# A change to a kernel

A Trainium2 kernel in raw Bass. Each change is traced through the code before it is run; then its result is given, and at the end why.

## The inputs

From the reference program:

~~~python
D_MODEL = 1024
BATCH = 1
SEQ = 1024
DEPTH = 2
DEC_BATCH = 8
DEC_SEQ = 8
PAST_LEN = 2048
PAGE_SIZE = 128
N_A = DEPTH // 2
N_B = DEPTH - N_A
D_RNN = D_MODEL
N_LRU_BLOCKS = 4
LRU_BW = D_RNN // N_LRU_BLOCKS
CONV_W = 4
C_GATE = 8.0
N_HEADS = 16
N_KV_HEADS = 4
HEAD_DIM = 64
GROUP = N_HEADS // N_KV_HEADS
WINDOW = 128
ATTN_BLOCK = WINDOW
N_BUCKETS = 32
MAX_DISTANCE = 128
D_FF = 3 * D_MODEL
FFN_CONV_W = 3
EPS = 1e-6
NEG_INF = -1e30
kernel_name = "yoco_rglru_swa_sink_convffn_step"
~~~

The reference program's inputs, by name, type and shape:

~~~text
x_prompt: float32 [1, 1024, 1024]
x_sample: float32 [8, 8, 1024]
state_lru_h: float32 [1, 8, 1024]
state_lru_conv: float32 [1, 8, 3, 1024]
state_ffn_conv: float32 [2, 8, 2, 3072]
cache_k_win: float32 [8, 128, 4, 64]
cache_v_win: float32 [8, 128, 4, 64]
a_norm: float32 [1, 1024]
a_w_in: float32 [1, 1024, 2048]
a_conv_w: float32 [1, 4, 1024]
a_conv_b: float32 [1, 1024]
a_gate_r_w: float32 [1, 4, 256, 256]
a_gate_r_b: float32 [1, 1024]
a_gate_i_w: float32 [1, 4, 256, 256]
a_gate_i_b: float32 [1, 1024]
a_lambda: float32 [1, 1024]
a_w_out: float32 [1, 1024, 1024]
kv_norm: float32 [1024]
w_kv: float32 [1024, 512]
b_kv: float32 [512]
k_norm: float32 [64]
b_norm: float32 [1, 1024]
w_q: float32 [1, 1024, 1024]
b_q: float32 [1, 1024]
q_norm: float32 [1, 64]
sinks: float32 [1, 16]
w_o: float32 [1, 1024, 1024]
b_o: float32 [1, 1024]
rel_bias: float32 [32, 16]
f_norm: float32 [2, 1024]
f_w_up: float32 [2, 1024, 6144]
f_conv_w: float32 [2, 3, 3072]
f_conv_b: float32 [2, 3072]
f_w_down: float32 [2, 3072, 1024]
~~~

## The kernel

This version passes the check below. Parts that the changes do not touch are left out, as marked.

~~~python
from contextlib import ExitStack
import numpy as np
import concourse.bass as bass
from concourse import mybir
P = 128
F32 = mybir.dt.float32
F32R = mybir.dt.float32r
ACT = mybir.ActivationFunctionType
ALU = mybir.AluOpType
AX_X = mybir.AxisListType.X
ds = bass.ds
D = 1024
SEQ = 1024
DEC_B = 8
DEC_T = 8
NS = DEC_B * DEC_T
T = SEQ + NS
KD = D // P
LRU_BLOCKS = 4
CONV_W = 4
D_FF = 3 * D
FT = D_FF // P
FFN_W = 3
HEADS = 16
KV_HEADS = 4
HD = 64
WIN = 128
# ... lines 28 to 34 left out
CHUNKS = [(0, 384), (384, 384), (768, 320)]
FB = 6
NFB = FT // FB
# ... lines 38 to 41 left out
N_KV = N_F0 + NFB * (FB + KD // 2)
N_Q = N_KV + 2
# ... lines 44 to 46 left out
(C_ANORM, C_CONVW, C_CONVB, C_RB, C_IB, C_LAM, C_KVN, C_BN, C_FN, C_BO, C_BQ, C_BKV, C_SCONV, C_SH) = \
    (0, 1, 5, 6, 7, 8, 9, 10, 11, 13, 14, 15, 16, 40)
NPROW = 48
# ... lines 50 to 52 left out
TB = (T + P - 1) // P
# ... lines 54 to 60 left out
class Tally:
    def __init__(self, eng, sem):
        self.eng, self.sem, self.at = eng, sem, 0
    def mark(self, ins):
        ins.then_inc(self.sem, 1)
        self.at = self.at + 1
    def settle(self):
        self.eng.wait_ge(self.sem, self.at)
def wait(eng, sem, value):
    if not isinstance(value, int) or value > 0:
        eng.wait_ge(sem, value)
def build(nc, A):
    with ExitStack() as ctx:
        def sem(name):
            return ctx.enter_context(nc.semaphore(name))
        base = (nc.sbuf_base + 63) // 64 * 64
        top = [base]
        def at(name, shape, dt, offset):
            return nc.alloc_sbuf_tensor_at(name, shape, dt, offset=offset)
        def take(name, shape, dt):
            offset = top[0]
            top[0] += (int(np.prod(shape[1:])) * 4 + 31) // 32 * 32
            return at(name, shape, dt, offset)
# ... lines 84 to 89 left out
        reg_b = top[0]
# ... lines 91 to 95 left out
        convin = take("convin", [P, 1120], F32)
        y = take("y", [P, T], F32)
        rstd = take("rstd", [P, T], F32)
        t1 = take("t1", [P, T], F32)
        t2 = take("t2", [P, T], F32)
        pcol = take("pcol", [P, KD, NPROW + 4], F32)
# ... lines 102 to 104 left out
        ident = take("ident", [P, P], F32)
        ones = take("ones", [P, P], F32)
        blockones = take("blockones", [P, P], F32)
        epst = take("epst", [P, 1], F32)
        hst = take("hst", [P, 2, 2 * TB], F32)
        qkn = take("qkn", [P, 2], F32)
# ... lines 111 to 116 stand in the diff
        assert top[0] <= nc.sbuf_usable_end, top[0]
        def split_of(big):
            return ([big[:, k, :] for k in range(FB)] + [sc4[:, k, :] for k in range(2)],
                    [big[:, FB + k, :] for k in range(FB)] + [sc4[:, 2 + k, :] for k in range(2)])
        split_a, split_b = split_of(sa), split_of(sb)
        z = at("z", [P, KD, T], F32, reg_b)
        xchi = at("xchi", [P, 2, T], F32R, reg_b + KD * T * 4)
        xclo = at("xclo", [P, 2, T], F32R, reg_b + (KD + 2) * T * 4)
        xcf = at("xcf", [P, 4, T], F32, reg_b + KD * T * 4)
# ... lines 126 to 131 stand in the diff
        vt = at("vt", [P, NB, 256], F32, reg_v)
        bias = at("bias", [P, HEADS, 2 * WIN], F32, reg_x)
        ck = at("ck", [P, DEC_B, 256], F32, reg_x + HEADS * 2 * WIN * 4)
        vp = at("vp", [P, NB - 1, 256], F32, reg_x + HEADS * 2 * WIN * 4)
        kct = at("kct", [P, 2, DEC_B * WIN], F32, reg_x + HEADS * 2 * WIN * 4 + DEC_B * 256 * 4)
# ... lines 137 to 155 left out
        ps = ctx.enter_context(nc.psum_tensor("ps", [P, 8, 512], F32))
        raw_ready = [sem(f"raw_ready{s}") for s in range(2)]
        hi_ready = [sem(f"hi_ready{s}") for s in range(2)]
        lo_ready = [sem(f"lo_ready{s}") for s in range(2)]
        bank_ready = [sem(f"bank_ready{b}") for b in range(6)]
        bank_free = [sem(f"bank_free{b}") for b in range(6)]
        rows_in = [sem(f"rows_in{i}") for i in range(9)]
# ... lines 163 to 169 stand in the diff
        dve_seq = sem("dve_seq")
        pool_seq = sem("pool_seq")
        sq_done = sem("sq_done")
        sq_added = sem("sq_added")
        stat_ready = sem("stat_ready")
        stat_sqrt = sem("stat_sqrt")
        xn_mult = sem("xn_mult")
        xn_hi = sem("xn_hi")
        xn_lo = sem("xn_lo")
        xn_lo_pool = sem("xn_lo_pool")
# ... lines 180 to 255 left out
        def chunk(c):
            return ds(CHUNKS[c][0], CHUNKS[c][1])
        def bank(b, c):
            return ps[:, b, 0:CHUNKS[c][1]]
# ... lines 260 to 273 left out
            return ap.rearrange("p (b c) -> p b c", c=KB)
        def requests(ap):
# ... lines 276 to 296 stand in the diff
        Z_LO_PARTS = 2 * Z_DVE
        Z_HI = 3 * (KD - 2) + 2
        Z_LO = Z_LO_PARTS + 2
        def z_split_by(c, k):
            if c < 2 and k < Z_DVE:
                return z_lo, Z_DVE * c + k + 1
# ... lines 303 to 309 stand in the diff
        def root_buffer(i):
            return rstd if i % 2 else convin
# ... lines 312 to 346 left out
        def job_out(job, bank_no):
# ... lines 348 to 354 left out
            _, tt, h = job
# ... lines 356 to 358 left out
        n_set_act, n_set_dve = (NSET + 1) // 2, NSET // 2
        GROUPS = [(0, 2), (2, 1), (3, 2), (5, 1), (6, 2), (8, 1)]
# ... lines 361 to 364 left out
        def end_out(m):
            q, g = ends[m]
            t0, nt = GROUPS[g]
# ... lines 368 to 440 left out
        def _(eng):
            def token_rows(tt):
                if tt < 8:
                    src, dst = A["x_prompt"][0, tt * P:(tt + 1) * P, :], xrows[:, tt, :]
                else:
                    src, dst = A["x_sample"].rearrange("b t d -> (b t) d"), xrows[0:NS, 8, :]
                eng.dma_start(dst, src).then_inc(rows_in[tt], 16)
# ... lines 448 to 467 left out
            def load(n, s, src, cols):
                if not isinstance(n, int):
                    n = eng.snap(eng.to_reg(n))
                    eng.wait_ge(rows_in[0], 16)
                wait(eng, lo_ready[s], n)
# ... lines 473 to 476 left out
            def gate_load(n, s, w, c):
                if not isinstance(n, int):
                    n = eng.snap(eng.to_reg(n))
                    eng.wait_ge(rows_in[0], 16)
                wait(eng, lo_ready[s], n)
# ... lines 482 to 484 left out
            def conv_loads(c):
                for s in range(2):
                    load(4 * c, s, w_cols(w_in, D + c * 256 + s * P), KD * P)
            def lru_loads(c):
                if not isinstance(c, int):
                    conv_loads(c)
                load(4 * c + 1, 0, w_cols(w_in, c * 256), KD * P)
# ... lines 492 to 503 stand in the diff
                for r, src in ((0, A["f_conv_w"][layer]), (3, A["f_conv_b"][layer:layer + 1, :]),
                               (4, A["state_ffn_conv"][layer].rearrange("b w d -> (b w) d"))):
# ... lines 506 to 626 left out
            for q in range(KD // 2):
# ... lines 628 to 635 left out
                for g in range(3):
                    t0, t1_ = 3 * g, min(3 * g + 3, 8)
# ... lines 638 to 653 left out
        def _(pe):
            pe.wait_ge(const_ready, 4)
            def set_up(first, end):
                for m in range(first, end):
                    job, bk = setup[m], SET_BANK[m]
                    before_m = [i for i in range(m) if SET_BANK[i] == bk]
                    if before_m:
                        pe.wait_ge(tr_act if before_m[-1] % 2 == 0 else tr_dve, before_m[-1] // 2 + 1)
                    if job[0] == "p":
                        pe.wait_ge(prm_in, 16 * N_PRM)
                        for i in range(4):
                            k = 4 * job[1] + i
                            last = pe.transpose(ps[:, bk, i * NPROW:(i + 1) * NPROW], prow[:, k * P:(k + 1) * P],
                                                ident[NS:NS + NPROW, NS:NS + NPROW])
                    elif job[0] == "f":
                        pe.wait_ge(frm_in, 16 * N_FRM)
                        for i in range(12):
                            k = 12 * job[1] + i
                            last = pe.transpose(ps[:, bk, i * NFROW:(i + 1) * NFROW], frow[:, k * P:(k + 1) * P],
                                                ident[0:NFROW, 0:NFROW])
                    else:
                        _, tt, h = job
                        w = P if tt < 8 else NS
                        pe.wait_ge(rows_in[tt], 16)
                        for i in range(4):
                            k = 4 * h + i
                            last = pe.transpose(ps[:, bk, i * w:(i + 1) * w], xrows[0:w, tt, k * P:(k + 1) * P],
                                                ident[0:w, 0:w])
                    last.then_inc(tr_ready, 1)
            def piece(n, s, c, nk, m, before=None, k0=0):
                wait(pe, bank_free[3 * s + c], n)
                out = bank(3 * s + c, c)
                mhi, mlo = m
                for k in range(nk):
                    if before:
                        before(c, k)
                    w = ds((k0 + k) * P, P)
                    pe.matmul(out, whi[s][:, w], mhi[k][:, chunk(c)], start=(k == 0), stop=False)
                    pe.matmul(out, whi[s][:, w], mlo[k][:, chunk(c)], start=False, stop=False)
                    last = pe.matmul(out, wlo[s][:, w], mhi[k][:, chunk(c)], start=False, stop=(k == nk - 1))
                last.then_inc(bank_ready[3 * s + c], 1)
            def unit(n, s, nk, m, before=None, stats_of=None):
                pe.wait_ge(hi_ready[s], n + 1)
                pe.wait_ge(lo_ready[s], n + 1)
# ... lines 698 to 702 left out
            def split_done(p, v=None):
                def before(c, k):
                    if (c, k) == (0, 0):
                        pe.wait_ge(xs_lo, xs_tiles(p) + FB)
                    if k == FB:
                        pe.wait_ge(xs_lo, xs_tiles(p) + FB + 2 * (c + 1))
                    if v is not None and k == 2 and c < 2:
# ... lines 710 to 768 stand in the diff
                unit(4 * c + 1, 0, KD, split_a)
                pe.wait_ge(xc_lo, 2 * c + 2)
                for m in range(2):
                    for s in (1, 0):
                        n = 4 * c + 2 - s
                        pe.wait_ge(hi_ready[s], n + 2)
                        pe.wait_ge(lo_ready[s], n + 2)
# ... lines 776 to 781 left out
            for ks in (range(KD - 2), range(KD - 2, KD)):
                for c in range(3):
                    for s in range(2):
                        if ks[0] == 0:
                            if c == 0:
                                pe.wait_ge(hi_ready[s], N_OUT + 1)
                                pe.wait_ge(lo_ready[s], N_OUT + 1)
# ... lines 789 to 817 left out
            def end_job(m):
# ... lines 819 to 828 left out
                t0, nt = GROUPS[g]
# ... lines 830 to 883 left out
            def place_free(u):
# ... lines 885 to 888 left out
                kind, i, c = turns[m - 2]
# ... lines 890 to 918 left out
            def sides(t, c):
                for kind, i, part in side_jobs(t, c):
                    place_free((kind, i, part))
                    if kind == "h":
                        head_stat(i, part)
                    elif kind == "s":
                        spread(i, part)
                    else:
                        prep_job(i)
            def kv_slots(q):
# ... lines 929 to 938 stand in the diff
                        pe.wait_ge(hi_ready[s], N_KV + 2)
                        pe.wait_ge(lo_ready[s], N_KV + 2)
# ... lines 941 to 947 stand in the diff
                                token_stat(i, part)
                    elif q == 1:
                        pe.wait_ge(hroot, 2)
                        state_job(0, 0)
                        state_job(0, 1)
# ... lines 953 to 959 stand in the diff
                pe.wait_ge(lo_ready[s], n + 1)
                for c in range(3):
                    piece(n, s, c, KD, split_b)
                    sides(t, c)
# ... lines 964 to 1118 left out
        def _(act):
            def set_up(first, end):
                for m in range(first, end, 2):
                    act.wait_ge(tr_ready, m + 1)
                    view, dst = job_out(setup[m], SET_BANK[m])
                    act.activation(dst, view, ACT.Copy).then_inc(tr_act, 1)
            def prep(n, s, cols, phase=""):
                act.wait_ge(raw_ready[s], raw_count_at(n, phase))
                wait(act, bank_ready[3 * s + 2], n)
                act.activation(whi[s][:, 0:cols], raw[s][:, 0:cols], ACT.Copy).then_inc(hi_ready[s], 1)
            def prep_gates(n, s):
                act.wait_ge(raw_ready[s], 16 * (n + 2))
                act.wait_ge(bank_ready[3 * s + 2], n)
                act.activation(whi[s][:, 0:4 * P], raw[s][:, 0:4 * P], ACT.Copy).then_inc(hi_ready[s], 2)
# ... lines 1133 to 1185 stand in the diff
                wait(act, stash_done, stashes)
                for c in range(3):
                    act.wait_ge(bank_ready[3 * s + c], n + 1)
                    lo, w = CHUNKS[c]
# ... lines 1190 to 1194 left out
            def lru_block(c, last):
# ... lines 1196 to 1213 left out
                wait(act, hlast_done, 2 * c)
                wait(act, z_ready, 2 * c)
# ... lines 1216 to 1219 left out
                for m in range(2):
                    for s, col in ((1, C_RB), (0, C_IB)):
                        n, kt = 4 * c + 2 - s + m, 2 * c + m
                        t = gate_tiles(c, m)[1 - s]
                        for ch in range(3):
# ... lines 1225 to 1227 left out
                            act.activation(t[:, chunk(ch)], bank(b, ch), ACT.Sigmoid,
                                           bias=pcol[:, ds(kt, 1), col]).then_inc(bank_free[b], 1)
# ... lines 1230 to 1400 left out
            def sides(t, c):
                for kind, i, part in side_jobs(t, c):
                    if kind == "h":
                        head_root(i, part)
                    elif kind == "p":
                        prep_out(i)
            def biased(m, s):
                act.wait_ge(bank_free[3 * s + 2], N_KV + m + 1)
                bias_s = pcol[:, 2 * m + s, C_BKV:C_BKV + 1]
                if m == 0:
                    act.activation(kf[:, s, KS:KT], kf[:, s, KS:KT], ACT.Identity, bias=bias_s).then_inc(kv_biased, 1)
                    keys = blocks(kf[:, s, 0:KS])[:, :, 1:KB]
                    act.activation(keys, keys, ACT.Identity, bias=bias_s).then_inc(kv_biased, 1)
                else:
                    v = (t1, t2)[s]
                    act.activation(v[:, :], v[:, :], ACT.Identity, bias=bias_s).then_inc(kv_biased, 1)
            act.wait_ge(strip_mm, 1)
            act.activation(strip_sb2[:, :], ps[0:HEADS, 7, 0:FV], ACT.Copy).then_inc(strip_cp, 1)
            for s in range(2):
# ... lines 1420 to 1424 left out
                act.activation(sq[:, 0:SEQ].rearrange("p (b q) -> p b q", b=NB), blocks(kf[:, s, 0:KS])[:, :, 1:KB],
                               ACT.Square).then_inc(hsq, 1)
# ... lines 1427 to 1431 left out
            def first_chunk(k):
# ... lines 1433 to 1435 left out
            def second_chunk(k):
# ... lines 1437 to 1439 left out
                elif k == 3:
                    prep(N_Q, 0, KD * P, "q")
# ... lines 1442 to 1453 stand in the diff
            def query_out(t, c):
                n, b = N_Q + t // 2, 3 * (t % 2) + c
                act.wait_ge(bank_ready[b], n + 1)
                act.activation(qz[:, t, chunk(c)], bank(b, c), ACT.Identity, bias=pcol[:, t, C_BQ:C_BQ + 1])\
                   .then_inc(bank_free[b], 1)
            def query_squares(t):
                act.wait_ge(bank_free[3 * (t % 2) + 2], N_Q + t // 2 + 1)
                if t >= 2:
                    act.wait_ge(hnorm, norms_at(t) + 1)
                act.activation(squares_of(2 + t)[:, 0:T], qz[:, t, :], ACT.Square).then_inc(hsq, 1)
# ... lines 1464 to 1509 left out
            def exps(i):
# ... lines 1511 to 1518 left out
                for j, w in enumerate(rows):
                    ins = act.activation(w, w, ACT.Exp, bias=st[:, 0, j:j + 1], scale=-1.0, accum_out=st[:, 1, j:j + 1])
# ... lines 1521 to 1547 left out
        def _(dve):
            seq = Tally(dve, dve_seq)
            dve.memset(ones[:, :], 1.0 / D).then_inc(const_ready, 1)
            dve.memset(epst[:, :], EPS).then_inc(const_ready, 1)
# ... lines 1552 to 1555 left out
            def set_up(first, end):
                for m in range(first + 1, end, 2):
                    dve.wait_ge(tr_ready, m + 1)
                    view, dst = job_out(setup[m], SET_BANK[m])
                    dve.tensor_copy(dst, view).then_inc(tr_dve, 1)
            def prep(n, s, cols):
                dve.wait_ge(hi_ready[s], n + 1)
                dve.tensor_tensor(wlo[s][:, 0:cols], raw[s][:, 0:cols], whi[s][:, 0:cols].bitcast(F32), ALU.subtract)\
                   .then_inc(lo_ready[s], 1)
            def prep_gates(n, s):
                dve.wait_ge(hi_ready[s], n + 2)
# ... lines 1567 to 1648 stand in the diff
            seq.mark(dve.reciprocal(spt[:, 0, :], spt[:, 0, :]))
            seq.settle()
            seq.mark(dve.tensor_tensor(spt[:, 0, :], spt[:, 0, :], spt[:, 1, :], ALU.mult))
            seq.settle()
            seq.mark(dve.tensor_tensor(spt[:, 1, :], spt[:, 0, :], spt[:, 0, :], ALU.mult))
# ... lines 1654 to 1670 left out
            def conv(taps, hist, w, b, hists, free_banks, n, before):
# ... lines 1672 to 1677 left out
                for i in range(taps):
                    t = taps - 1 - i
                    for o, g, m in ((yp, gp[:, t:t + SEQ], "p"), (ys, gs[:, :, t:t + DEC_T], "s")):
                        if i == 0:
                            ins = dve.tensor_scalar(o, g, w(t), b, ALU.mult, ALU.add)
                        else:
                            ins = dve.scalar_tensor_tensor(o, g, w(t), o, ALU.mult, ALU.add)
# ... lines 1685 to 1774 left out
            def added(n, i, s, c, bias_col):
# ... lines 1776 to 1778 left out
                if bias_col is None:
                    ins = dve.tensor_tensor(xt, bank(b, c), xt, ALU.add)
                else:
                    ins = dve.scalar_tensor_tensor(xt, bank(b, c), pcol[:, ds(2 * i + s, 1), bias_col], xt,
                                                   ALU.add, ALU.add)
                ins.then_inc(bank_free[b], 1)
            def residual(n, i, next_cols, bias_col=None, low=None):
                for s in range(2):
# ... lines 1787 to 1789 left out
                    if low:
                        p, gain, big = low
# ... lines 1792 to 1918 left out
            def token_inverse(i):
                dve.wait_ge(hroot, means_at(i) + 1)
                dve.reciprocal(hst[:, i % 2, :], hst[:, i % 2, :]).then_inc(hinv, 1)
            def spread_norm(i, c):
                dve.wait_ge(hspread, spreads_at(i) + c + 1)
                root = spread_out(i, c)
                if i >= 2:
                    q = qz[:, i - 2, chunk(c)]
                    dve.scalar_tensor_tensor(q, q, qkn[:, 0:1], root, ALU.mult, ALU.mult).then_inc(hnorm, 1)
# ... lines 1928 to 1933 left out
                dve.scalar_tensor_tensor(keys, keys, qkn[:, 1:2], root[:, 0:nb * WIN].rearrange("p (b q) -> p b q", b=nb),
                                         ALU.mult, ALU.mult).then_inc(hnorm, 1)
            def head_norm(i):
                root, q = root_buffer(i), qz[:, i - 2, :]
# ... lines 1938 to 1941 left out
                dve.scalar_tensor_tensor(q, q, qkn[:, 0:1], root[:, 0:T], ALU.mult, ALU.mult).then_inc(hnorm, 1)
            dve.tensor_scalar(qkn[:, 0:1], qkn[:, 0:1], SCALE, None, ALU.mult).then_inc(k_gap, 1)
# ... lines 1944 to 1948 left out
            dve.wait_ge(k_gap, 3)
            dve.wait_ge(hmean, 1)
# ... lines 1951 to 1957 stand in the diff
                for c in range(3):
                    spread_norm(i, c)
            dve.wait_ge(x_saved, 16)
            dve.wait_ge(xn_mult, 24 * 2)
            dve.wait_ge(sink_in, 16 * 17)
            dve.tensor_copy(bias[:, :, WIN - 1:WIN], sinkb[:, :].rearrange("p (h o) -> p h o", o=1)).then_inc(bias_sink, 1)
            for t in range(KD - 1):
# ... lines 1965 to 1967 left out
                if t == KD - 3:
                    dve.wait_ge(prep_cp, N_CK)
                    for a in range(2):
                        ins = dve.memset(kct[:, a, :].rearrange("p (r w) -> p r w", w=WIN)[:, :, 0:1], 0.0)
                    ins.then_inc(cache_gap, 1)
            token_inverse(KD)
            def before_exp(i):
# ... lines 1975 to 1999 left out
                for j, (w, sc, bs) in enumerate(parts):
                    ins = dve.tensor_tensor_reduce(w, sc, bs, -1.0, 3.0e38, ALU.add, ALU.min, st[:, 0, j:j + 1])
# ... lines 2002 to 2055 left out
            def low(k):
                dve.wait_ge(z_hi, Z_HI + k + 1)
                dve.tensor_tensor(split_o[1][k], qz[:, k, :], split_o[0][k].bitcast(F32), ALU.subtract).then_inc(z_lo, 1)
# ... lines 2059 to 2081 left out
        def _(pool):
            seq = Tally(pool, pool_seq)
            seq.mark(pool.memset(ident[:, :], 0.0))
            seq.settle()
            pool.affine_select(out=ident[:, :], in_=ident[:, :], compare_op=ALU.not_equal, fill=1.0, base=0,
                               pattern=[[-1, P]], channel_multiplier=1).then_inc(const_ready, 1)
            def add(v, k, c):
# ... lines 2089 to 2100 stand in the diff
            def sum_squares(v):
                for c in range(3):
                    seq.mark(pool.memset(t2[:, chunk(c)], 0.0))
                seq.settle()
                with pool.Fori(0, KD - 1) as k:
                    for c in range(3):
                        add(v, k, c)
                for c in range(3):
# ... lines 2109 to 2124 stand in the diff
                wait(pool, stash_done, stashes)
                pool.tensor_copy(gs[:, :, 0:hist], src.rearrange("p o (b w) -> p (o b) w", b=DEC_B))\
                    .then_inc(hist_ready, 1)
            def new_state(hist, dst_p, dst_s, b, n):
                gp, gs = sp_view(convin, hist)
# ... lines 2130 to 2133 left out
            def lru_block(c, last):
# ... lines 2135 to 2139 left out
                if last:
                    for ch in range(3):
                        for k in range(Z_DVE if ch < 2 else 0, KD - 2):
                            pool.wait_ge(z_hi, (KD - 2) * ch + k + 1)
                            pool.tensor_tensor(split_a[1][k][:, chunk(ch)], z[:, k, chunk(ch)],
                                               split_a[0][k][:, chunk(ch)].bitcast(F32), ALU.subtract).then_inc(z_lo_pool, 1)
                for m in range(2):
# ... lines 2147 to 2149 left out
                    if not last:
# ... lines 2151 to 2154 left out
                        pool.tensor_tensor(zt, zt, h, ALU.mult).then_inc(z_ready, 1)
                    pool.tensor_copy(lstash[:, ds(kt, 1), 35:36], h[:, SEQ - 1:SEQ].rearrange("p (o t) -> p o t", o=1))
                    pool.tensor_copy(lstash[:, ds(kt, 1), 24:32].rearrange("p o b -> p (o b)"),
                                     requests(h[:, SEQ:T])[:, :, DEC_T - 1]).then_inc(hlast_done, 1)
# ... lines 2159 to 2162 left out
            def ffn(layer):
                base = layer * FT
                with pool.Fori(0, FT) as f:
# ... lines 2166 to 2168 left out
                    gp, _ = sp_view(convin, 2)
                    pool.wait_ge(conv_done, 2 * (KD + g) + 2)
                    pool.tensor_copy(fstash[:, ds(f, 1), 0:2], gp[:, SEQ:SEQ + 2].rearrange("p (o w) -> p o w", o=1))
                    pool.tensor_copy(fstash[:, ds(f, 1), 2:18].rearrange("p o (b w) -> p (o b) w", b=DEC_B),
                                     gs[:, :, DEC_T:]).then_inc(stash_done, 1)
# ... lines 2174 to 2183 stand in the diff
                if i == NB // 2:
                    pool.wait_ge(cv_in, 16)
# ... lines 2186 to 2194 left out
                pool.tensor_tensor(w, w, inv.broadcast_to([P, m, w.shape[2]]), ALU.mult).then_inc(p_ready, 1)
# ... lines 2196 to 2224 left out
    arrays, A = {}, {}
# ... lines 2226 to 2228 left out
        A[name] = nc.dram_tensor(f"in_{name}", a.shape, _mybir.dt.from_np(a.dtype), kind="ExternalInput").ap()
    for name, shape in _OUTS:
        A[name] = nc.dram_tensor(f"out_{name}", shape, _mybir.dt.float32, kind="ExternalOutput").ap()
# ... lines 2232 to 2234 left out
~~~

## The check

Each version is built for the chip and then run in the instruction-level simulator with its race detector on. The run must end, and the outputs must be finite and agree with the reference within bounds. A version can fail by a data race, a semaphore race, a deadlock, NaN or inf, wrong values, a read of memory that it has not written, or a refusal by the build. The simulator fills memory that was never written with NaN and refuses most reads of bytes that still belong to an earlier tile. The race detector takes semaphore waits and drains, with what follows from them, as order. Queue order serves between TensorE's matmuls and transposes, except in the row-tile case below; on another engine it does not order a compute instruction's write after an earlier compute instruction's read, whatever the distance. It also counts as data races, when nothing orders them, two engines on one PSUM bank and 32-partition quadrant, reads included; two matmuls from different row tiles of one tiling mode into one bank and quadrant; and two Pool instructions in which different Q7 cores both read or both write the same 16 partitions, the cores being counted from each operand's start partition. A wait on an engine's compute instruction covers its earlier compute instructions. Most reads of SBUF or PSUM bytes last written under another tensor's name are refused, padding included.

## Change 1, to the kernel above

~~~diff
--- before.py
+++ after.py
@@ -111,6 +111,7 @@
         sp = take("sp", [P, 2, KD], F32)
         spt = take("spt", [P, 4, KD], F32)
         h0a = take("h0a", [P, 2, DEC_B], F32)
+        an = take("an", [P, KD], F32)
         sinkb = take("sinkb", [P, HEADS], F32)
         sinks_s = take("sinks_s", [P, KV_HEADS], F32)
         stat = take("stat", [P, 3, 4 * NPB], F32)
@@ -126,6 +127,8 @@
         xrows = at("xrows", [P, 9, D], F32, reg_b)
         prow = xrows[NS:NS + NPROW, 8, :]
         frow = at("frow", [NFROW, D_FF], F32, reg_b + 9 * D * 4)
+        anrow = at("anrow", [KD, P], F32, reg_b + 9 * D * 4 + D_FF * 4)
+        assert 9 * D * 4 + D_FF * 4 + P * 4 <= 2 * FB * T * 4
         qz = at("qz", [P, KD, T], F32, reg_a)
         kf = at("kf", [P, 2, KT], F32, reg_a + KD * T * 4)
         reg_v = reg_a + KD * T * 4 + 2 * KT * 4
@@ -163,7 +166,12 @@
         const_ready = sem("const_ready")
         prm_in = sem("prm_in")
         frm_in = sem("frm_in")
-        sq_dve = sem("sq_dve")
+        an_in = sem("an_in")
+        an_tr = sem("an_tr")
+        an_ready = sem("an_ready")
+        in_root = sem("in_root")
+        in_inv = sem("in_inv")
+        in_spread = sem("in_spread")
         tr_ready = sem("tr_ready")
         tr_act = sem("tr_act")
         tr_dve = sem("tr_dve")
@@ -276,21 +284,19 @@
             return ap.rearrange("p (b t) -> p b t", b=DEC_B)
         def w_cols(w, col):
             return w.rearrange("(k p) n -> p k n", p=P)[:, :, ds(col, P)]
-        setup = [("x", tt, half) for tt in range(3) for half in range(2)]
-        setup += [("x", tt, half) for tt in range(3, 6) for half in range(2)]
-        setup += [("p", half) for half in range(2)]
-        setup += [("x", tt, half) for tt in range(6, 9) for half in range(2)]
-        setup += [("f", half) for half in range(2)]
-        SET_BANK = [0, 1, 2, 3, 4, 5] + [0, 1, 2, 3, 4, 5] + [0, 1] + [2, 1, 4, 5, 2, 1] + [6, 7]
-        SET_END = [6, 14, 20]
-        SQ_ACT = [4, 6, 6]
+        setup = [("x", tt, half) for tt in range(9) for half in range(2)]
+        setup += [(kind, half) for kind in "pf" for half in range(2)]
+        SET_BANK = [0, 1, 2, 3, 4, 5] + [1, 2, 4, 5, 1, 2] + [4, 5, 1, 2, 4, 5] + [7, 7, 6, 7]
+        SET_END = [6, 12, 18]
         NSET = len(setup)
+        in_sums = hst[:, 0, 0:9]
+        N_ROWS = 9
         def sq_base(v):
-            return 0 if v == 0 else 24 * v - 24 + sum(SQ_ACT)
+            return N_ROWS + 24 * (v - 1)
+        def roots_base(v):
+            return 3 * (v - 1)
         def lo_base(u):
-            return 0 if u == 0 else 3 * KD + 3 * KD // 2 * (u - 1)
-        def lo_base_pool(u):
-            return 3 * KD // 2 * (u - 1)
+            return 3 * KD // 2 * u
         def xs_tiles(p):
             return 12 * p
         Z_DVE = 3
@@ -303,7 +309,7 @@
             return z_lo_pool, (KD - 2 - Z_DVE) * c + k + 1 - (Z_DVE if c < 2 else 0)
         def norm_buffer(u, i):
             w = CHUNKS[i // KD][1]
-            if u == 0 or i % 4 < 2:
+            if i % 4 < 2:
                 return y[:, ds((i % 2) * 384, w)]
             return convin[:, ds(8 + (i % 2) * 384, w)]
         BY_TOKEN = (0, 1, KD, KD + 1)
@@ -492,12 +498,13 @@
                 gate_load(4 * c + 1, 1, A["a_gate_r_w"], c)
                 gate_load(4 * c + 2, 0, A["a_gate_i_w"], c)
                 load(4 * c + 3, 1, w_cols(w_in, c * 256 + P), KD * P)
-            for tt in range(6):
+            for tt in range(3):
+                token_rows(tt)
+            eng.dma_start(anrow[:, :], A["a_norm"].rearrange("o (k p) -> (o k) p", p=P)).then_inc(an_in, 16)
+            conv_loads(0)
+            for tt in range(3, 9):
                 token_rows(tt)
             parameter_rows()
-            conv_loads(0)
-            for tt in range(6, 9):
-                token_rows(tt)
             count = 0
             for layer in range(2):
                 o = 20 * layer
@@ -710,59 +717,68 @@
                         stats(v, c + 1)
                 return before
             def stats(v, c):
-                if v == 0:
-                    pe.wait_ge(sq_added, sum(SQ_ACT[:c + 1]))
-                    pe.wait_ge(sq_dve, c + 1)
-                else:
-                    pe.wait_ge(sq_added, sq_base(v) + 22 + c)
+                pe.wait_ge(sq_added, sq_base(v) + 22 + c)
                 if c == 2:
-                    pe.wait_ge(stat_sqrt, 3 * v + 1)
-                out = bank(6 + c % 2, c)
-                last = pe.matmul(out, ones[:, :], t2[:, chunk(c)], start=True, stop=(v > 0))
-                if v == 0:
-                    last = pe.matmul(out, ones[:, :], convin[:, ds(384, CHUNKS[c][1])], start=False, stop=True)
-                last.then_inc(stat_ready, 1)
-            def first_pair(n, m, u, v, slots=None, ready=None):
+                    pe.wait_ge(stat_sqrt, roots_base(v) + 1)
+                pe.matmul(bank(6 + c % 2, c), ones[:, :], t2[:, chunk(c)], start=True, stop=True).then_inc(stat_ready, 1)
+            def first_pair(n, m, u, slots=None, ready=None):
                 ready = ready or normed(u)
-                def first_piece(c, k):
-                    if (c, k) == (0, KD - 2):
-                        stats(0, 1)
-                    if (c, k) == (1, KD // 2):
-                        stats(0, 2)
-                    ready(c, k)
                 for c in range(3):
                     for s in range(2):
                         if c == 0:
                             pe.wait_ge(hi_ready[s], n + 1)
                             pe.wait_ge(lo_ready[s], n + 1)
-                        piece(n, s, c, KD, m, None if s else first_piece if v == 0 and c < 2 else ready)
+                        piece(n, s, c, KD, m, None if s else ready)
                         if slots:
                             slots(2 * c + s)
-                        if (v, c, s) == (0, 0, 0):
-                            set_up(SET_END[1], SET_END[2])
-                        elif (v, c, s) == (0, 0, 1):
-                            pe.wait_ge(tr_act, SET_END[2] // 2)
-                            pe.wait_ge(tr_dve, SET_END[2] // 2)
-                        elif (v, c, s) == (0, 1, 1):
-                            pe.wait_ge(stat_sqrt, 3)
-                            set_up(SET_END[2], NSET)
             def normed(u):
                 def before(c, k):
-                    if k % 2 == 0 and u == 0:
-                        pe.wait_ge(xn_lo, 8 * c + k + 2)
-                    elif k % 2 == 0:
-                        pe.wait_ge(xn_lo, lo_base(u) + 4 * c + k // 2 + 1)
-                        pe.wait_ge(xn_lo_pool, lo_base_pool(u) + 4 * c + k // 2 + 1)
+                    pe.wait_ge(xn_lo if k % 2 == 0 else xn_lo_pool, lo_base(u) + 4 * c + k // 2 + 1)
                 return before
-            set_up(0, SET_END[1] - 2)
-            stats(0, 0)
-            set_up(SET_END[1] - 2, SET_END[1])
-            pe.wait_ge(tr_act, SET_END[1] // 2)
-            pe.wait_ge(tr_dve, SET_END[1] // 2)
+            def root_spread(c):
+                pe.wait_ge(in_inv, c + 1)
+                if c == 1:
+                    pe.wait_ge(an_ready, 1)
+                elif c == 2:
+                    pe.wait_ge(xn_mult, KD)
+                for tt in range(3 * c, 3 * c + 3):
+                    w = P if tt < 8 else NS
+                    last = pe.matmul(ps[:, 6 + c % 2, (tt - 3 * c) * P:(tt - 3 * c) * P + w],
+                                     in_sums[0:w, tt:tt + 1].broadcast_to([w, P]), ident[0:w, 0:w], start=True, stop=True)
+                last.then_inc(in_spread, 1)
+            def first_products():
+                set_up(0, SET_END[0])
+                pe.wait_ge(an_in, 16)
+                pe.transpose(ps[:, 7, 0:KD], anrow[:, :], ident[0:KD, 0:KD]).then_inc(an_tr, 1)
+                root_spread(0)
+                set_up(SET_END[0], SET_END[1])
+                for c in range(3):
+                    for s in range(2):
+                        if c == 0:
+                            pe.wait_ge(hi_ready[s], 1)
+                            pe.wait_ge(lo_ready[s], 1)
+                        if s == 0:
+                            pe.wait_ge(tr_act, SET_END[c] // 2)
+                            pe.wait_ge(tr_dve, SET_END[c] // 2)
+                        def ready(c, k):
+                            if (c, k) == (1, KD - 2):
+                                root_spread(2)
+                            normed(0)(c, k)
+                        piece(0, s, c, KD, split_a, None if s else ready)
+                        if (c, s) == (0, 0):
+                            root_spread(1)
+                            set_up(SET_END[1], SET_END[2])
+                        elif (c, s) == (1, 1):
+                            pe.wait_ge(xn_mult, 2 * KD)
+                            set_up(SET_END[2], SET_END[2] + 1)
+                        elif (c, s) == (2, 0):
+                            set_up(SET_END[2] + 1, SET_END[2] + 2)
+                pe.wait_ge(xn_mult, 3 * KD)
+                set_up(SET_END[2] + 2, NSET)
             xc_split = ([xchi[:, k, :] for k in range(2)], [xclo[:, k, :] for k in range(2)])
             def lru_block(c, first=False):
                 if first:
-                    first_pair(0, split_a, 0, 0)
+                    first_products()
                 else:
                     for s in range(2):
                         unit(4 * c, s, KD, split_a)
@@ -929,10 +945,10 @@
                 if q == 3:
                     pe.wait_ge(strip_in, 32)
                     pe.wait_ge(strip_one, 1)
-                    pe.wait_ge(stat_sqrt, 8)
+                    pe.wait_ge(stat_sqrt, roots_base(2) + 2)
                     pe.matmul(ps[0:HEADS, 7, 0:FV], strip_in_sb[:, FV:FV + HEADS], strip_in_sb[:, 0:FV], start=True,
                               stop=True).then_inc(strip_mm, 1)
-            first_pair(N_KV, split_b, None, 2, kv_slots, split_done(1, 2))
+            first_pair(N_KV, split_b, None, kv_slots, split_done(1, 2))
             for c in range(3):
                 for s in range(2):
                     if c == 0:
@@ -941,7 +957,7 @@
                     piece(N_KV + 1, s, c, KD, split_b)
                     q = 2 * c + s
                     if q == 0:
-                        pe.wait_ge(stat_sqrt, 9)
+                        pe.wait_ge(stat_sqrt, roots_base(2) + 3)
                         pe.wait_ge(strip_cp, 1)
                         for i in range(2):
                             for part in range(3):
@@ -953,7 +969,7 @@
                     elif q >= 3:
                         state_job(0, 2 * (q - 2))
                         state_job(0, 2 * (q - 2) + 1)
-            first_pair(N_Q, split_b, 1, None, lambda q: sides(q % 2, q // 2))
+            first_pair(N_Q, split_b, 1, lambda q: sides(q % 2, q // 2))
             for t in range(2, KD - 1):
                 n, s = N_Q + t // 2, t % 2
                 pe.wait_ge(hi_ready[s], n + 1)
@@ -1133,53 +1149,62 @@
             act.wait_ge(const_ready, 4)
             def apart():
                 act.wait_ge(const_ready, 4)
-            def square(v, k, c):
-                act.wait_ge(sq_added, sq_base(v) + 3 * k + c - 2)
-                act.activation(t1[:, chunk(c)], x[:, k, chunk(c)], ACT.Square).then_inc(sq_done, 1)
             def root(v, c):
-                act.wait_ge(stat_ready, 3 * v + c + 1)
+                act.wait_ge(stat_ready, roots_base(v) + c + 1)
                 act.activation(rstd[:, chunk(c)], bank(6 + c % 2, c), ACT.Sqrt, bias=epst[:, 0:1])\
                    .then_inc(stat_sqrt, 1)
-            def norm_hi(u, v, chunks, m, between=None):
+            def norm_hi(u, chunks, m, between=None):
                 for c in chunks:
                     for k in range(KD):
                         act.wait_ge(xn_mult, 24 * u + 8 * c + k + 1)
                         act.activation(m[0][k][:, chunk(c)], norm_buffer(u, 8 * c + k), ACT.Copy).then_inc(xn_hi, 1)
                         if between:
                             between(k)
-                        if k == (3 if v else 5) and c < 2 and v is not None and (v, c) != (0, 0):
-                            root(v, c + 1)
-                if u > 0 and chunks[-1] == 2:
+                if chunks[-1] == 2:
                     act.wait_ge(xn_lo, lo_base(u + 1))
-                    act.wait_ge(xn_lo_pool, lo_base_pool(u + 1))
-            def squares_in(c, ks):
-                act.wait_ge(tr_act, SET_END[c] // 2)
-                act.wait_ge(tr_dve, SET_END[c] // 2)
-                for k in ks:
-                    i = sum(SQ_ACT[:c]) + k
-                    wait(act, sq_added, i - 1 if i >= 2 else 0)
-                    act.activation(t1[:, ds((i % 2) * 384, CHUNKS[c][1])], x[:, k, chunk(c)], ACT.Square)\
-                       .then_inc(sq_done, 1)
-            set_up(0, SET_END[0])
-            squares_in(0, range(SQ_ACT[0]))
-            set_up(SET_END[0], SET_END[1] - 2)
-            root(0, 0)
-            set_up(SET_END[1] - 2, SET_END[1])
+                    act.wait_ge(xn_lo_pool, lo_base(u + 1))
+            def row_squares(tt):
+                w = P if tt < 8 else NS
+                wait(act, sq_done, tt)
+                act.wait_ge(rows_in[tt], 16)
+                act.activation(t1[0:w, 0:D], xrows[0:w, tt, :], ACT.Square, accum_out=in_sums[0:w, tt:tt + 1]).then_inc(sq_done, 1)
+            def row_roots(c):
+                for tt in range(3 * c, 3 * c + 3):
+                    act.wait_ge(sq_done, tt + 1)
+                for w, t0, t1_ in ((P, 3 * c, min(3 * c + 3, 8)), (NS, 8, 9))[:2 if c == 2 else 1]:
+                    act.activation(in_sums[0:w, t0:t1_], in_sums[0:w, t0:t1_], ACT.Sqrt, scale=1.0 / D,
+                                   bias=epst[0:w, 0:1]).then_inc(in_root, 1)
+            act.activation(spt[:, 0, 0:1], epst[:, 0:1], ACT.Sqrt)
+            row_squares(0)
+            set_up(0, 1)
+            row_squares(1)
+            set_up(2, 3)
+            row_squares(2)
+            row_roots(0)
+            set_up(4, 5)
+            prep(0, 0, KD * P)
             def first_chunk_in(k):
-                if k == 0:
-                    prep(0, 0, KD * P)
-                if k < SQ_ACT[1]:
-                    squares_in(1, [k])
-                if k == SQ_ACT[1]:
+                if k in (1, 3, 5):
+                    row_squares((k - 1) // 2 + 3)
+                elif k in (2, 4, 6):
+                    set_up(SET_END[0] + k - 2, SET_END[0] + k - 1)
+                if k == 6:
+                    row_roots(1)
+                elif k == 7:
                     prep(0, 1, KD * P)
-                    root(0, 1)
-            norm_hi(0, 0, [0], split_a, first_chunk_in)
-            set_up(SET_END[1], SET_END[2])
-            norm_hi(0, 0, [1], split_a, lambda k: squares_in(2, range(SQ_ACT[2])) if k == 3 else None)
-            norm_hi(0, 0, [2], split_a)
-            set_up(SET_END[2], NSET)
+            def second_chunk_in(k):
+                if k < 3:
+                    row_squares(k + 6)
+                elif k == 3:
+                    row_roots(2)
+                elif k < 7:
+                    set_up(SET_END[1] + 2 * (k - 4), SET_END[1] + 2 * (k - 4) + 1)
+            norm_hi(0, [0], split_a, first_chunk_in)
+            norm_hi(0, [1], split_a, second_chunk_in)
+            norm_hi(0, [2], split_a, lambda k: set_up(SET_END[2], SET_END[2] + 1) if k == 3 else None)
             act.wait_ge(sp_ready, 1)
             act.activation(spt[:, 1, :], spt[:, 0, :], ACT.Exp, scale=-1.0).then_inc(sp_exp, 1)
+            set_up(SET_END[2] + 2, NSET)
             def evac_conv(s, n, hist, convs, stashes):
                 gp, gs = sp_view(convin, hist)
                 wait(act, conv_done, convs)
@@ -1442,12 +1467,12 @@
                 elif k == 5:
                     state_copy(0, 4)
                     state_copy(0, 5)
-            norm_hi(1, None, [0], split_b, first_chunk)
-            norm_hi(1, None, [1], split_b, second_chunk)
+            norm_hi(1, [0], split_b, first_chunk)
+            norm_hi(1, [1], split_b, second_chunk)
             prep(N_Q, 1, KD * P, "q")
             state_copy(0, 6)
             state_copy(0, 7)
-            norm_hi(1, None, [2], split_b)
+            norm_hi(1, [2], split_b)
             for s in range(2):
                 biased(1, s)
             act.wait_ge(states_out, 16 * 6)
@@ -1567,82 +1592,72 @@
                 dve.tensor_tensor(wlo[s][:, 0:4 * P], raw[s][:, 0:4 * P], whi[s][:, 0:4 * P].bitcast(F32), ALU.subtract)\
                    .then_inc(lo_ready[s], 2)
             def recip(v, c):
-                dve.wait_ge(stat_sqrt, 3 * v + c + 1)
+                dve.wait_ge(stat_sqrt, roots_base(v) + c + 1)
                 seq.mark(dve.reciprocal(rstd[:, chunk(c)], rstd[:, chunk(c)]))
-            def norm(u, gain, v, chunks, m, between=None):
-                if len(chunks) > 1:
-                    for c in chunks:
-                        norm(u, gain, v, [c], m, between)
-                    return
-                if v and chunks[0] > 0:
-                    recip(v, chunks[0])
-                c = chunks[0]
+            def norm(u, c, m, times, between=None):
                 for j in range(KD + 1):
                     i = 8 * c + j
                     if j < KD:
-                        if j == 0 and v is not None:
-                            seq.settle()
-                        if u == 0 and i >= 2:
-                            dve.wait_ge(xn_lo, i - 1)
-                        elif u > 0 and i >= 4 and i % 2 == 0:
-                            dve.wait_ge(xn_lo, lo_base(u) + i // 2 - 1)
-                        elif u > 0 and i >= 4:
-                            dve.wait_ge(xn_lo_pool, lo_base_pool(u) + i // 2 - 1)
-                        dve.scalar_tensor_tensor(norm_buffer(u, i), x[:, j, chunk(c)],
-                                                 pcol[:, j, gain:gain + 1], rstd[:, chunk(c)], ALU.mult, ALU.mult)\
-                           .then_inc(xn_mult, 1)
+                        if i >= 4:
+                            dve.wait_ge(xn_lo if i % 2 == 0 else xn_lo_pool, lo_base(u) + i // 2 - 1)
+                        times(j, norm_buffer(u, i)).then_inc(xn_mult, 1)
                     if j >= 1:
                         k = j - 1
-                        if u == 0 or k % 2 == 0:
+                        if k % 2 == 0:
                             dve.wait_ge(xn_mult, 24 * u + i)
                             dve.wait_ge(xn_hi, 24 * u + i)
                             dve.tensor_tensor(m[1][k][:, chunk(c)], norm_buffer(u, i - 1),
                                               m[0][k][:, chunk(c)].bitcast(F32), ALU.subtract).then_inc(xn_lo, 1)
                         if between:
                             between(k)
-            def squares_in(c):
+            def norm_in(c, between):
+                dve.wait_ge(in_spread, c + 1)
                 dve.wait_ge(tr_act, SET_END[c] // 2)
                 dve.wait_ge(tr_dve, SET_END[c] // 2)
-                wait(dve, stat_ready, c)
-                w = CHUNKS[c][1]
-                part, total = convin[:, 0:w], convin[:, 384:384 + w]
-                for k in range(SQ_ACT[c], KD):
-                    seq.mark(dve.tensor_tensor(part if k > SQ_ACT[c] else total, x[:, k, chunk(c)], x[:, k, chunk(c)], ALU.mult))
-                    seq.settle()
-                    if k > SQ_ACT[c]:
-                        ins = dve.tensor_tensor(total, total, part, ALU.add)
-                        if k < KD - 1:
-                            seq.mark(ins)
-                            seq.settle()
-                        else:
-                            ins.then_inc(sq_dve, 1)
+                def times(j, out):
+                    return dve.scalar_tensor_tensor(out, x[:, j, chunk(c)], an[:, j:j + 1], bank(6 + c % 2, c),
+                                                    ALU.mult, ALU.mult)
+                norm(0, c, split_a, times, between)
+            def row_inverse(c):
+                dve.wait_ge(in_root, c + 1 + (c == 2))
+                if c < 2:
+                    dve.reciprocal(in_sums[:, 3 * c:3 * c + 3], in_sums[:, 3 * c:3 * c + 3]).then_inc(in_inv, 1)
+                    return
+                dve.reciprocal(in_sums[:, 6:8], in_sums[:, 6:8])
+                dve.reciprocal(in_sums[0:NS, 8:9], in_sums[0:NS, 8:9]).then_inc(in_inv, 1)
             set_up(0, SET_END[0])
-            squares_in(0)
-            set_up(SET_END[0], SET_END[1])
-            recip(0, 0)
+            dve.wait_ge(an_tr, 1)
+            dve.tensor_copy(an[:, :], ps[:, 7, 0:KD]).then_inc(an_ready, 1)
+            row_inverse(0)
+            dve.wait_ge(an_ready, 1)
             def first_chunk_in(k):
                 if k == 0:
                     prep(0, 0, KD * P)
-                elif k == 2:
-                    squares_in(1)
-                elif k == KD - 1:
+                elif k in (3, 4, 5):
+                    set_up(SET_END[0] + 2 * (k - 3), SET_END[0] + 2 * (k - 3) + 2)
+                elif k == 7:
+                    row_inverse(1)
                     prep(0, 1, KD * P)
-            dve.wait_ge(tr_act, SET_END[1] // 2)
-            dve.wait_ge(tr_dve, SET_END[1] // 2)
-            norm(0, C_ANORM, 0, [0], split_a, first_chunk_in)
-            recip(0, 1)
-            set_up(SET_END[1], SET_END[2])
-            norm(0, C_ANORM, 0, [1], split_a, lambda k: squares_in(2) if k == 3 else None)
-            recip(0, 2)
-            norm(0, C_ANORM, 0, [2], split_a)
-            set_up(SET_END[2], NSET)
-            dve.wait_ge(sq_dve, 3)
+            def second_chunk_in(k):
+                if k in (1, 2, 3):
+                    set_up(SET_END[1] + 2 * (k - 1), SET_END[1] + 2 * (k - 1) + 2)
+                elif k == 5:
+                    row_inverse(2)
+            norm_in(0, first_chunk_in)
+            norm_in(1, second_chunk_in)
+            norm_in(2, None)
+            set_up(SET_END[2], SET_END[2] + 2)
+            dve.wait_ge(xn_lo, lo_base(1))
+            dve.wait_ge(xn_lo_pool, lo_base(1))
             seq.mark(dve.memset(convin[:, 0:CONV_W - 1], 0.0))
+            dve.wait_ge(tr_act, SET_END[2] // 2 + 1)
+            dve.wait_ge(tr_dve, SET_END[2] // 2 + 1)
             lam = pcol[:, :, C_LAM]
             seq.mark(dve.tensor_scalar(spt[:, 2, :], lam, -1.0, 0.0, ALU.mult, ALU.max))
             seq.mark(dve.tensor_scalar(spt[:, 3, :], lam, 0.0, None, ALU.max))
             seq.settle()
             dve.tensor_tensor(spt[:, 0, :], spt[:, 2, :], spt[:, 3, :], ALU.add).then_inc(sp_ready, 1)
+            set_up(SET_END[2] + 2, NSET)
             dve.wait_ge(sp_exp, 1)
             seq.mark(dve.tensor_scalar(spt[:, 0, :], spt[:, 1, :], 2.0, None, ALU.add))
             seq.settle()
@@ -1951,7 +1966,10 @@
             for c in range(3):
                 for s in range(2):
                     kv_out(1, s, c)
-                norm(1, C_BN, None, [c], split_b, lambda k: prep(N_Q, 0, KD * P) if (c, k) == (1, 4) else None)
+                norm(1, c, split_b,
+                     lambda j, out: dve.scalar_tensor_tensor(out, x[:, j, chunk(c)], pcol[:, j, C_BN:C_BN + 1],
+                                                             rstd[:, chunk(c)], ALU.mult, ALU.mult),
+                     lambda k: prep(N_Q, 0, KD * P) if (c, k) == (1, 4) else None)
                 if c == 1:
                     prep(N_Q, 1, KD * P)
             for i in range(2):
@@ -2089,12 +2107,12 @@
                 pool.wait_ge(sq_done, sq_base(v) + 3 * k + c + 1)
                 pool.wait_ge(sq_added, sq_base(v) + 3 * k + c - 2)
                 pool.tensor_tensor(t2[:, chunk(c)], t2[:, chunk(c)], t1[:, chunk(c)], ALU.add).then_inc(sq_added, 1)
-            def norm_lo(u, c):
+            def norm_lo(u, c, m):
                 for k in range(1, KD, 2):
                     pool.wait_ge(xn_mult, 24 * u + 8 * c + k + 1)
                     pool.wait_ge(xn_hi, 24 * u + 8 * c + k + 1)
-                    pool.tensor_tensor(split_b[1][k][:, chunk(c)], norm_buffer(u, 8 * c + k),
-                                       split_b[0][k][:, chunk(c)].bitcast(F32), ALU.subtract).then_inc(xn_lo_pool, 1)
+                    pool.tensor_tensor(m[1][k][:, chunk(c)], norm_buffer(u, 8 * c + k),
+                                       m[0][k][:, chunk(c)].bitcast(F32), ALU.subtract).then_inc(xn_lo_pool, 1)
             def bias_table():
                 pool.dma_start(strip_in_sb[0:BUCKETS, FV:FV + HEADS], A["rel_bias"]).then_inc(strip_in, 16)
                 pool.dma_start(strip_in_sb[:, 0:FV], A["onehot"]).then_inc(strip_in, 16)
@@ -2109,16 +2127,12 @@
                     add(v, KD - 1, c)
                 if v == 2:
                     bias_table()
-            for i, (c, k) in enumerate((c, k) for c in range(3) for k in range(SQ_ACT[c])):
-                t = t1[:, ds((i % 2) * 384, CHUNKS[c][1])]
-                pool.wait_ge(sq_done, i + 1)
-                if k == 0:
-                    pool.tensor_copy(t2[:, chunk(c)], t).then_inc(sq_added, 1)
-                else:
-                    pool.wait_ge(sq_added, i)
-                    pool.tensor_tensor(t2[:, chunk(c)], t2[:, chunk(c)], t, ALU.add).then_inc(sq_added, 1)
-            pool.wait_ge(tr_act, n_set_act)
-            pool.wait_ge(tr_dve, n_set_dve)
+            pool.wait_ge(sq_done, N_ROWS)
+            pool.memset(t2[:, 0:1], 0.0).then_inc(sq_added, N_ROWS)
+            for c in range(3):
+                norm_lo(0, c, split_a)
+            pool.wait_ge(tr_act, SET_END[2] // 2 + 1)
+            pool.wait_ge(tr_dve, SET_END[2] // 2 + 1)
             def history(hist, src, convs, stashes):
                 _, gs = sp_view(convin, hist)
                 wait(pool, conv_done, convs)
@@ -2174,10 +2188,12 @@
             pool.wait_ge(z_ready, KD)
             pool.wait_ge(hlast_done, KD)
             sum_squares(1)
+            pool.wait_ge(tr_act, n_set_act)
+            pool.wait_ge(tr_dve, n_set_dve)
             ffn(0)
             sum_squares(2)
             for c in range(3):
-                norm_lo(1, c)
+                norm_lo(1, c, split_b)
             pool.wait_ge(prep_tr, N_CK)
             pool.memset(vp[:, :, :], 0.0).then_inc(vp_zero, 1)
             for i in range(NSTEP):
~~~

### Trace

1. The hunks in order.
 - Buffers: `an` [P, 8] is added in SBUF, and `anrow` [8, 128] is placed behind `frow`.
 - Semaphores: `sq_dve` goes; `an_in`, `an_tr`, `an_ready`, `in_root`, `in_inv`, `in_spread` come.
 - Tables: `setup` becomes 18 x jobs, then p, p, f, f. `SET_BANK`, `SET_END` = [6, 12, 18], `sq_base`, `roots_base` and `lo_base` change. `in_sums` aliases `hst[:, 0, 0:9]`, and `norm_buffer` alternates four slots for u = 0 too.
 - DMA queue: order becomes rows 0-2, anrow, conv loads, rows 3-8, parameters.
 - PE: `stats` is simplified; `root_spread` (banks 6, 7, 6) and `first_products` are new.
 - ACT: row squares with `accum_out`, row roots, reordered set-ups.
 - DVE: `norm` takes a `times` function; `norm_in` and `row_inverse` are new.
 - Pool: `norm_lo` also serves u = 0; the squares loop becomes one memset that adds 9.

2. Space and new operands. `an` adds 32 bytes. The assert gives 36864 + 12288 + 512 = 49664, against 2*6*1088*4 = 52224. `hst` holds 18 columns per row and nine are used. `t1[0:w, 0:D]` needs 1024 of 1088 columns. All fit.

3. Row statistics. `row_squares(tt)` waits `rows_in[tt]` and `sq_done` at tt, which orders the reuse of `t1`. The `row_roots` increments make `in_root` 1, 2, then 4 (two instructions for c = 2). `row_inverse` waits `c + 1 + (c == 2)`, that is 1, 2, 4. Column 8 is read and written only on partitions 0:64, so no unwritten partition is read. The first c = 2 reciprocal carries no increment, but the next one on the same engine does, and a wait covers earlier instructions.

4. `root_spread`. The stationary operand is one column broadcast to [w, 128] and the moving one is `ident[0:w, 0:w]`, giving out[p, j] = in_sums[j]. Writes start at columns 0, 128 and 256, the last 64 wide for tt = 8, so 320 in all. Each `start=True` clears only bits, as the Trainium skill's PSUM page states, so the neighbours' data stay. Do banks 6 and 7 clash?
 - Bank 7: the transpose of `anrow` is read by DVE before `an_ready`, which spread 1 awaits.
 - Bank 6: spread 2 awaits `xn_mult` 8, the last chunk 0 read.
 - Job 18 (bank 7) awaits 16. Job 19 awaits `tr_act` 10 for job 18. Job 20 (bank 6) follows `xn_mult` 24. Job 21 awaits `tr_dve` 10.
 All of these are ordered.

5. Split counters. DVE adds four to `xn_lo` per chunk and Pool four to `xn_lo_pool`, so both reach 12 = `lo_base(1)` after u = 0. Mult i = 4 waits `xn_lo` 1 and i = 5 waits `xn_lo_pool` 1, each the reader of the slot reused four back. The convin slots end at 8 + 768 = 776 of 1120. DVE waits both counters at 12 before its memset of convin.

6. Is there a cycle in chunk 1? PE after piece (0, 0) runs jobs 12-17 on banks 4, 5, 1, 2, 4, 5.
 - Job 16 shares bank 4 with job 12, so PE waits `tr_act` 7. ACT copies job 12 in `second_chunk_in(4)`, after `xn_mult` 13.
 - DVE issues mult 13 at j = 4 of chunk 1, before `between(3)`, where `set_up(16, 18)` waits `tr_ready` 18.
 - ACT therefore reaches its job 12 copy and releases PE. Job 17 needs `tr_dve` 7 (job 13), done in DVE's `between(1)`.
 - Entry to chunk 1 needs `in_spread` 2, issued by PE before job 12.
 There is no cycle.

7. Product banks against set-up banks. `piece` writes bank 3s + c, and `wait(pe, bank_free[...], 0)` emits nothing for n = 0. Chunk 0 uses banks 0 and 3. Their jobs 0 and 3 are covered by `tr_act` and `tr_dve` at 3. This closes.

8. Chunk 1, s = 0 writes bank 1. The last set-up job there is 14: indices 12-17 are 4, 5, 1, 2, 4, 5. Job 14 is even, so ACT copies it out and makes `tr_act` 8. What does PE know before the first matmul?
 - In the set-up it waits at most `tr_act` 7 (from job 16) and `tr_dve` 7 (from job 17).
 - Piece (0, 1) has `before` None, so it adds no wait.
 - At (1, 0): `pe.wait_ge(tr_act, SET_END[c] // 2)` with c = 1 is 6, and likewise for `tr_dve`.
 - `ready(1, 0)` waits `xn_lo` 0 + 4 + 0 + 1 = 5. DVE signals that after k = 0 of chunk 1, when ACT need only have passed `xn_hi` 9.

9. ACT's position. Job 14 is `second_chunk_in(5)`: `set_up(12 + 2, 15)`, after ACT's split of k = 5, which needs `xn_mult` 14. DVE issues mult 14 only after leaving `between(3)`, hence after `tr_ready` 18. So the copy out of bank 1 starts after PE's set-up has ended, while PE is free to run piece (0, 1) and then write bank 1. No edge leads from the job 14 copy to the `start=True` matmul at `ps[:, 1, 0:384]`. The copy reads x transposes there (4*128 = 512 columns, read through `job_out`'s view). This is an unordered ACT read and PE write of the same bytes and bank.

10. Could an indirect edge help? For bank 4 there is one: `ready(1, 7)` waits `xn_lo_pool` 8, Pool waits `xn_hi` 16, and ACT's job 16 copy precedes that split. For bank 1 the equivalent edge comes only at later k, after k = 0 has already written. The removed code waited `tr_act` and `tr_dve` at `SET_END[2] // 2` after (0, 0, 1), before any chunk 1 piece; the new wait at c = 1 is 6.

11. Remaining places. Chunk 2 waits 9 and 9, which covers jobs 15 and 17 in banks 2 and 5. The dummy Sqrt into `spt` is covered by DVE's later `tr_act` wait. Pool's `sq_added` jump to 9 matches `sq_base(1)` = 9.

12. Weighing. One fault stands: PE's piece (1, 0) overwrites bank 1 with only `tr_act` 7 guaranteed where 8 is needed. The missing order exists on every schedule, and the detector judges by waits rather than timing, so the forecast is a race report on PSUM bank 1, ahead of any wrong values.

Verdict before the run: it fails with a data race (chance of passing: 6 in 100).

### Result

The version deadlocked.

~~~text
DeadlockException: Deadlock detected!
simulate(): machine quiescent with 42 timeline(s) still parked — deadlock:
  core 0 I-12632: parked on SemWait { wait: SyncWait { sync_type: semaphore, id: 141, ant_name: Some("sq_done"), wait_mode: sem_ge_imm, wait_value: Some(9), wait_reg: None }, receive_overhead_ns: 8 }
  core 0 I-152: parked on SemWait { wait: SyncWait { sync_type: semaphore, id: 105, ant_name: Some("lo_ready1"), wait_mode: sem_ge_imm, wait_value: Some(1), wait_reg: None }, receive_overhead_ns: 0 }
  core 0 I-712: parked on SemWait { wait: SyncWait { sync_type: semaphore, id: 148, ant_name: Some("xn_lo_pool"), wait_mode: sem_ge_imm, wait_value: Some(1), wait_reg: None }, receive_overhead_ns: 29 }
~~~

## Trying a fix

The message prints three of 42 parked timelines. Pool is parked on `sq_done` 9 in `pool.wait_ge(sq_done, N_ROWS)`, which the change put before `norm_lo(0, c, split_a)`. DVE's multiply i = 5 of chunk 0 is parked on `xn_lo_pool` 1, Pool's first split. ACT has counted rows 0-2, then 3 and 4 at k = 1 and 3; k = 5 needs `xn_mult` 6, that same multiply. So `sq_done` stays at 5. `lo_ready1` 1 fits `gate_load(4 * c + 1, 1, ...)`, behind DVE's `prep(0, 1, KD * P)` at k = 7. Pool must split before it waits for all rows; the splits use no row sum. The fault of trace steps 8 and 9 is real too: bank 1 needs `tr_act` 8, so the wait at c = 1 is raised to 9.

~~~diff
--- before.py
+++ after.py
@@ -759,6 +759,6 @@
                             pe.wait_ge(lo_ready[s], 1)
                         if s == 0:
-                            pe.wait_ge(tr_act, SET_END[c] // 2)
-                            pe.wait_ge(tr_dve, SET_END[c] // 2)
+                            pe.wait_ge(tr_act, SET_END[min(2 * c, 2)] // 2)
+                            pe.wait_ge(tr_dve, SET_END[min(2 * c, 2)] // 2)
                         def ready(c, k):
                             if (c, k) == (1, KD - 2):
@@ -2128,8 +2128,8 @@
                 if v == 2:
                     bias_table()
+            for c in range(3):
+                norm_lo(0, c, split_a)
             pool.wait_ge(sq_done, N_ROWS)
             pool.memset(t2[:, 0:1], 0.0).then_inc(sq_added, N_ROWS)
-            for c in range(3):
-                norm_lo(0, c, split_a)
             pool.wait_ge(tr_act, SET_END[2] // 2 + 1)
             pool.wait_ge(tr_dve, SET_END[2] // 2 + 1)
~~~

Pool's first split needs only `xn_mult` 2 and `xn_hi` 2, so multiply 5 is released and the row squares follow. `sq_added` still reaches 9 before `sum_squares(1)`. PE's waits become 3, 9, 9. The new risk is a cycle at c = 1, but jobs 12 to 17 are already issued there, and their copies need chunk 1 multiplies and splits, not `in_spread` 3. What remains is a fault in left-out lines that the deadlock hid. Chance of passing: 82 in 100.

The patched version passed the check.

The pass shows that the deadlock is gone and that the raised wait closes no new cycle. The raised wait only adds order, so it cannot have freed the parked engines: the Pool hunk did. No run reported the bank 1 race, so the need for the other hunk rests on reading the code; the patched version was not run on a chip. The Pool hunk only reorders. The other orders more than bank 1 needs: `tr_act` 8 would do, so 9 also holds piece (1, 0) back until ACT's job 16 copy, and `tr_dve` 9 covers banks 2 and 5.

## Why change 1 failed

The deciding rule comes from the code: no wait may depend on an increment behind itself. Before the change DVE split all of u = 0 itself, so nothing in that pass depended on Pool's splits. A chip would hang too, since these semaphore waits are in the program.

For bank 1 the rule is that a bank's last copy out must be ordered before the matmul that overwrites it. The removed waits after the first two pieces gave that order.

The trace in hindsight. Step 5 failed. It quoted "i = 5 waits `xn_lo_pool` 1" and stated that Pool adds four per chunk, without checking that Pool reaches `norm_lo`. Step 11 compared only the value of `sq_added` with `sq_base(1)`, and passed over the `sq_done` wait beside it. Step 6 looked for a cycle only in chunk 1, among PE, ACT and DVE; "There is no cycle" left out Pool and chunk 0. Setting `pool.wait_ge(sq_done, N_ROWS)` against `row_squares(k + 6)` in `second_chunk_in` would have shown it.

The bank 1 fault of steps 8 to 10 holds on recount, but the failing run stopped in chunk 0, before it could be met. Step 12's "One fault stands" was false: the deadlock was a second fault, and it comes earlier.

To carry over. When a change makes another engine feed a buffer rotation, list the waits ahead of that engine's first increment and place each awaited increment in its producer's program. If one lies behind a step that needs the rotation to advance, the engines deadlock, even where every final count agrees.
